# A change to a kernel

A Trainium2 kernel in Tile. Each change is traced through the code before it is run; then its result is given, and at the end why.

## The inputs

From the reference program:

~~~python
D_MODEL = 1024
BATCH = 1
SEQ = 1024
DEPTH = 1
HEAD_DIM = 64
NA_HEADS = 8
NA_WIDTH = NA_HEADS * HEAD_DIM
NA_KH = 8
NA_KW = 16
GRID_W = 64
SWA_Q_HEADS = 8
SWA_KV_HEADS = 2
SWA_WIDTH = SWA_Q_HEADS * HEAD_DIM
SWA_KV_WIDTH = SWA_KV_HEADS * HEAD_DIM
SWA_WINDOW = 128
SWA_BLOCK = 128
ROPE_THETA = 10000.0
MIX_WIDTH = NA_WIDTH + SWA_WIDTH
LN_EPS = 1e-5
MASK_VALUE = -1e30
SECTION_WIDTHS = (NA_WIDTH, NA_WIDTH, NA_WIDTH, NA_WIDTH, SWA_WIDTH, SWA_KV_WIDTH, SWA_KV_WIDTH, SWA_WIDTH)
IN_WIDTH = sum(SECTION_WIDTHS)
SPLIT_POINTS = tuple(sum(SECTION_WIDTHS[:i + 1]) for i in range(len(SECTION_WIDTHS) - 1))
DEEPNORM_ALPHA = (2.0 * DEPTH) ** 0.25
DEEPNORM_BETA = (8.0 * DEPTH) ** -0.25
kernel_name = "hymba_natten_swa_deepnorm_encoder"
_drawn_inputs = setup_inputs
def setup_inputs(seed: int = 0) -> dict:
    key = jax.random.key(seed)
    k_x, k_in, k_rpb, k_sink, k_out, k_g, k_b = jax.random.split(key, 7)
    x = jax.random.normal(k_x, (BATCH, SEQ, D_MODEL), jnp.float32)
    col_scale = jnp.concatenate([
        jnp.ones((2 * NA_WIDTH,), jnp.float32),
        jnp.full((NA_WIDTH,), DEEPNORM_BETA, jnp.float32),
        jnp.ones((NA_WIDTH + SWA_WIDTH + SWA_KV_WIDTH,), jnp.float32),
        jnp.full((SWA_KV_WIDTH,), DEEPNORM_BETA, jnp.float32),
        jnp.ones((SWA_WIDTH,), jnp.float32),
    ])
    w_in = jax.random.normal(k_in, (DEPTH, D_MODEL, IN_WIDTH), jnp.float32) * (D_MODEL ** -0.5) * col_scale
    rel_pos_bias = 0.02 * jax.random.normal(k_rpb, (DEPTH, NA_HEADS, 2 * NA_KH - 1, 2 * NA_KW - 1), jnp.float32)
    sink_logits = 0.5 * jax.random.normal(k_sink, (DEPTH, SWA_Q_HEADS), jnp.float32)
    w_out = jax.random.normal(k_out, (DEPTH, MIX_WIDTH, D_MODEL), jnp.float32) * (MIX_WIDTH ** -0.5) * DEEPNORM_BETA
    ln_gain = 1.0 + 0.02 * jax.random.normal(k_g, (DEPTH, D_MODEL), jnp.float32)
    ln_bias = 0.02 * jax.random.normal(k_b, (DEPTH, D_MODEL), jnp.float32)
    return {"x": x, "w_in": w_in, "rel_pos_bias": rel_pos_bias, "sink_logits": sink_logits,
            "w_out": w_out, "ln_gain": ln_gain, "ln_bias": ln_bias}
def setup_inputs(seed=0):
    import zlib
    import numpy as np
    out = dict(_drawn_inputs(seed))
    spreads = {}
    factors = {'rel_pos_bias': 64.0, 'sink_logits': 64.0, 'ln_gain': 7.316, 'ln_bias': 7.415}
    for name, (base, spread) in spreads.items():
        noise = np.random.default_rng([zlib.crc32(name.encode()), seed]).standard_normal(out[name].shape)
        drawn = base * np.exp(spread * noise) if base else spread * noise
        out[name] = __import__('jax').numpy.asarray(drawn.astype(out[name].dtype))
    for name, factor in factors.items():
        out[name] = (out[name] * factor).astype(out[name].dtype)
    return out
~~~

## The kernel

This version passes the check below. Parts that the changes do not touch are left out, as marked.

~~~python
from contextlib import ExitStack
import concourse.bass as bass
import concourse.tile as tile
from concourse import mybir
from concourse.masks import make_identity
F32 = mybir.dt.float32
F32R = mybir.dt.float32r
F16 = mybir.dt.float16
I32 = mybir.dt.int32
AF = mybir.ActivationFunctionType
ALU = mybir.AluOpType
S = 1024
D = 1024
HD = 64
GW = 64
ROWS = 16
KT = D // 128
ALPHA = 2.0 ** 0.25
# ... lines 19 to 39 stand in the diff
BOFF = (0, NKEY[0], NKEY[0], NKEY[0] + NKEY[1])
BTOT = 2 * (NKEY[0] + NKEY[1] + NKEY[3])
ROPE_PERM = list(range(0, 16)) + list(range(32, 48)) + list(range(16, 32)) + list(range(48, 64))
SWAP = list(range(16, 32)) + list(range(0, 16))
def hybrid_block(ctx, tc, xT, x, wt, wv, wo, bias, sink, gain, lbias, cos, sin, bmask, out):
# ... lines 45 to 51 stand in the diff
    ps2 = ctx.enter_context(tc.tile_pool(name="ps2", bufs=2, space=PS))
    ps1 = ctx.enter_context(tc.tile_pool(name="ps1", bufs=1, space=PS))
    def bank(tag):
        bufs = {"pj": 2, "s": 3, "t": 2, "ot": 1}[tag]
# ... lines 56 to 84 stand in the diff
    class Op:
        def __init__(self, eng, fn, deps, prio):
            self.eng, self.fn, self.deps, self.step = eng, fn, [d for d in deps if d is not None], None
            self.prio, self.born, self.lag = prio, clock["step"], 2 if eng == "sp" else 0
        def emit(self):
            self.fn()
            self.step = -1 if clock["step"] is None else clock["step"]
    def enq(eng, fn, *deps, prio=1):
        op = Op(eng, fn, deps, prio)
        if clock["step"] is None:
            op.emit()
        else:
            queues[eng].append(op)
        return op
    def pop(eng, n, top=1):
        q = queues[eng]
        ready = [op for op in q if op.prio <= top and all(d.step is not None and d.step + d.lag < clock["step"] for d in op.deps)]
        for op in sorted(ready, key=lambda op: op.prio)[:n]:
            q.remove(op)
            op.emit()
    def need(*ops):
        for op in ops:
            if op.step is None:
                need(*op.deps)
                queues[op.eng].remove(op)
                op.emit()
# ... lines 111 to 188 stand in the diff
        live = clock["step"] is not None
        sl = slice(512 * half, 512 * half + 512)
# ... lines 191 to 197 stand in the diff
        o5 = enq(eng, lambda: mul.tensor_add(raw, raw, sw), o3, o4)
        return raw, o1, o5
    def evac(name, half, ps):
        sl = slice(512 * half, 512 * half + 512)
        kind = name.rstrip("0123")
        p = int(name[-1]) if name[-1].isdigit() else 0
        if kind in ("kb", "qb"):
            raw, o1, o5 = rope(ps, half)
            if kind == "kb":
                split_k("b", half, raw, o5)
            else:
                split_q(f"b{p}", half, raw, o5)
            return [o1]
        if kind == "k":
            return split_k(p, half, ps)
        if kind == "q":
            return split_q(p, half, ps)
        e = 4 + p if kind == "zb" else p
# ... lines 216 to 231 stand in the diff
            need(*groups[-2])
        return bank("pj")
    def project(name):
        n = ORDER.index(name)
        w_split(2 * n + 2)
        for half in range(2):
            ps = new_group()
            for k in range(KT):
                if k % 4 == 0:
                    need(w_ops[2 * n + k // 4])
# ... lines 242 to 249 stand in the diff
            groups.append(evac(name, half, ps))
            yield
    fill = []
    def pump_all(names):
        fill.extend(project(n) for n in names)
        pump(10 ** 6)
    def pump(n):
        while n > 0 and fill:
# ... lines 258 to 260 left out
            except StopIteration:
                fill.pop(0)
    with ExitStack() as vctx:
        vp = vctx.enter_context(tc.tile_pool(name="vp", bufs=2))
        vw = vctx.enter_context(tc.tile_pool(name="vw", bufs=1))
        wvh, wvl = [], []
        warm = vp.tile([128, 512], F16, name="warm", bufs=1)
        nc.vector.memset(warm, 0.0)
        ps = bank("ot")
        for _ in range(6):
            nc.tensor.matmul(ps, warm[:, :128], warm, start=True, stop=True)
        def load_x(half, k, cuts=(0, 512)):
            raw = vp.tile([128, 512], F32, tag="xr", name="xraw", bufs=4)
            for a, b in zip(cuts, cuts[1:]):
                nc.sync.dma_start(raw[:, a:b], xT[half, k, :, a:b])
                yield
            for a, b in zip(cuts, cuts[1:]):
                (nc.scalar.copy if len(cuts) == 2 else nc.vector.tensor_copy)(xh[half, k][:, a:b], raw[:, a:b])
                yield
            for a, b in zip(cuts, cuts[1:]):
                nc.vector.tensor_sub(xl[half, k][:, a:b], raw[:, a:b], xh[half, k][:, a:b].bitcast(F32))
                yield
        def load_wv(k, cuts=(0, 640)):
            raw = vp.tile([128, 640], F32, tag="wvr", name="wvraw", bufs=3)
            for a, b in zip(cuts, cuts[1:]):
                nc.sync.dma_start(raw[:, a:b], wv[k, :, a:b])
# ... lines 287 to 289 left out
            wvh.append(h)
            wvl.append(l)
            for a, b in zip(cuts, cuts[1:]):
                nc.scalar.copy(h[:, a:b], raw[:, a:b])
                yield
            for a, b in zip(cuts, cuts[1:]):
                nc.vector.tensor_sub(l[:, a:b], raw[:, a:b], h[:, a:b].bitcast(F32))
                yield
        def interleave(*gens):
            gens = list(gens)
            while gens:
                gens = [g for g in gens if next(g, g) is not g]
        def v_mms(ps, t, a, k, passes=(0, 1, 2)):
            ts = slice(128 * (t % 4), 128 * (t % 4) + 128)
            cs = slice(320 * a, 320 * a + 320)
            for i in passes:
# ... lines 306 to 319 stand in the diff
            first = load_wv(0, (0, 320, 640)), load_x(0, 0, (0, 256, 512))
            for i in (0, 1, 1):
                next(first[i])
            interleave(*first)
            interleave(load_wv(1), load_x(0, 1))
            for k in range(KT):
                if k + 2 < KT:
                    interleave(load_wv(k + 2), load_x(0, k + 2))
# ... lines 328 to 355 stand in the diff
        for i0, i1 in ((0, 4), (4, 5)):
            ps = bank("s")
            for i in range(i0, i1):
                nc.tensor.transpose(ps[:, 128 * (i - i0):128 * (i - i0) + 128], vmax[:, 128 * i:128 * i + 128], identf)
            nc.vector.tensor_reduce(cm[:, i0:i1], ps[:, :128 * (i1 - i0)].rearrange("p (i c) -> p i c", c=128),
                                    axis=mybir.AxisListType.X, op=ALU.max)
        nc.vector.tensor_scalar_max(cm, cm, 2.0 ** -100)
        nc.vector.tensor_scalar(p2.bitcast(I32), cm.bitcast(I32), 0x7F800000, None, op0=ALU.bitwise_and)
        nc.vector.tensor_scalar_mul(ss[:, 1, :], p2, 2.0 ** -14)
        nc.vector.reciprocal(ss[:, 0, :], ss[:, 1, :])
        nc.vector.tensor_scalar_mul(ss[:, 1, :], ss[:, 1, :], 1.0 / PSCALE)
        scr = vw.tile([128, 640], F32, name="scr")
        for i0, i1 in ((0, 4), (4, 5)):
            ps = bank("s")
            for i in range(i0, i1):
                nc.tensor.transpose(ps[:, 128 * (i - i0):128 * (i - i0) + 128],
                                    ss[:, 0, i:i + 1].to_broadcast([128, 128]), identf)
            nc.vector.tensor_copy(scr[:, 128 * i0:128 * i1], ps[:, :128 * (i1 - i0)])
        nc.vector.tensor_copy(vsc[:, 0:4], ss[:, 1, 0:4])
# ... lines 375 to 381 stand in the diff
            nc.vector.tensor_mul(v32[t], v32[t], scr)
            nc.scalar.copy(vt[:, :, 0, :], v3)
            nc.vector.tensor_sub(vt[:, :, 1, :], v3, vt[:, :, 0, :])
            nc.gpsimd.tensor_scalar_mul(vb[:, t], vt[:, 8:10], 1.0)
            nc.sync.dma_start(
                vd[:, 128 * t:128 * t + 128, :].rearrange("q p e -> p q e"),
                vt[:, 0:8].rearrange("p (q h) i e -> p q (h i e)", h=2))
# ... lines 389 to 396 stand in the diff
    def gather_v(p, b):
        w = WINW[b]
        t = ap.tile([128, 4, 256], F16, tag="va", name=f"va{p}_{b}", bufs=5)
        bulk["last"] = bulk["step"]
        nc.sync.dma_start(t[:4 * w], vwin[b][p].rearrange("(g i) (c e) -> (i c) g e", g=4, e=256))
        va[p, b] = t
    def unit_list():
        us = []
        for p in range(4):
            for j in range(2):
                for i in range(8):
                    us.append(("b", p, j, i, i % 2 == 1))
        for p in range(4):
            for j in range(2):
                for b in range(4):
                    for half in range(2):
                        us.append(("a", p, j, (b, half), half == 1))
        return us
    units = unit_list()
    split = [ap.tile([128, 3, 2, 128], F16, name=f"split{i}", bufs=1) for i in range(NSPLIT)]
    sns = [ap.tile([128, 388], F32, name=f"sn{i}", bufs=1) for i in range(2)]
# ... lines 418 to 421 left out
    st = {}
    on = {}
    def geom(u):
        g, p, j, t, _ = u
        if g == "a":
            b, half = t
            w = WINW[b]
            return NKEY[b], [4 * w] * 3
        lo, hi = max(t - 1, 0), min(t + 2, 8)
        return 128 * (hi - lo), [128] * (hi - lo)
    def stage_load(u):
        g, p, j, t, _ = u
        n, _c = geom(u)
        if g == "a":
            b, half = t
            if half == 0 and b != 2:
                bulk["last"] = clock["step"] + 1
# ... lines 439 to 446 stand in the diff
        ps = bank("s")
        if g == "a":
            b, half = t
# ... lines 450 to 456 stand in the diff
            lo = max(t - 1, 0) * 128
            kv = p // 2
            sl = [stks[w, "b", kv][:, lo:lo + n] for w in ("kh", "kl")]
            bias_t = bm[:, 128 if t == 0 else 0:(128 if t == 0 else 0) + n]
            h = 2 * p + j
            init = nsk[:, h:h + 1]
        nc.tensor.matmul(ps[:, :n], q, sl[0], start=True, stop=False)
        nc.tensor.matmul(ps[:, :n], q, sl[1], start=False, stop=True)
        s0 = sns[units.index(u) % 2]
        sn = s0[:, 384 - n:]
# ... lines 467 to 473 stand in the diff
        st[u, "nm"] = nm
    def stage_exp(u):
        n, _c = geom(u)
        m = n + 1 if u[0] == "b" else n
        sn, nm = st.pop((u, "sn")), st.pop((u, "nm"))
        pt = st.pop((u, "ps"))
        k = units.index(u) % 4
        if k == 0:
            st["sm"] = ap.tile([128, 4], F32, tag="sm", name="sm", bufs=4)
        sm = st["sm"]
        st[units.index(u) // 4, "sm"] = sm
        nc.scalar.activation(pt[:, :m], sn[:, :m], AF.Exp, bias=nm, scale=-1.0, accum_out=sm[:, k:k + 1])
        st[u, "p"] = pt
    def stage_tr(u):
        g, p, j, t, _ = u
        n, ch = geom(u)
        pt = st.pop((u, "p"))
        c, m = ch[0], len(ch)
        hl = split[units.index(u) % NSPLIT]
        src = pt[:, :n].rearrange("p (k c) -> p k c", c=c)
        nc.scalar.activation(hl[:, :m, 0, :c], src, AF.Copy, scale=PSCALE)
        nc.vector.scalar_tensor_tensor(hl[:, :m, 1, :c], src, PSCALE, hl[:, :m, 0, :c],
                                       op0=ALU.mult, op1=ALU.subtract)
        tr = ap.tile([128, 6, 128], F16, tag="tr", name="tr", bufs=BH)
        nc.sync.dma_start(tr[:, :2 * m, :], hl[:, :m].rearrange("p k i c -> p (k i c)"), transpose=True)
        st[u, "tr"] = tr
    def quad(q):
        g, p, j, t, _ = units[4 * q]
        return g, p, j, t // 4 if g == "b" else t[0] // 2
    def stage_pv(q):
        ps = st[q, "o"] = bank("t")
        for m in range(4):
            u = units[4 * q + m]
            g, p, j, t, _ = u
            n, ch = geom(u)
            tr = st.pop((u, "tr"))
            c = ch[0]
            mms = []
            for i in range(len(ch)):
                if g == "a":
                    b, half = t
                    v = [va[p, b][:c, i + half, 128 * j + 64 * e:128 * j + 64 * e + 64] for e in range(2)]
# ... lines 516 to 519 left out
            for i, (a, b_) in enumerate(mms):
                nc.tensor.matmul(ps[:, HD * m:HD * m + HD], a, b_, start=(i == 0), stop=(i == len(mms) - 1))
    def stage_on(q):
        g, p, j, h = quad(q)
        ps = st.pop((q, "o"))
        ri = ap.tile([128, 4], F32, tag="ri", name="ri", bufs=4)
        nc.vector.reciprocal(ri, st.pop((q, "sm")))
        if j == 0:
            on[g, p, h] = ap.tile([128, 4, 2, HD], F32, tag="on", name="on", bufs=2)
        nc.vector.tensor_mul(on[g, p, h][:, :, j, :], ps[:, :4 * HD].rearrange("p (m e) -> p m e", e=HD),
                             ri.unsqueeze(2).to_broadcast([128, 4, HD]))
    def stage_ot(q):
# ... lines 532 to 534 left out
        need(*stk_ops.get(f"zb{p}" if g == "b" else f"z{p}", ()))
        ps = bank("ot")
        o = on.pop((g, p, h))
        for i in range(4):
            nc.tensor.transpose(ps[:, 128 * i:128 * i + 128], o[:, i].rearrange("p h e -> p (h e)"), identf)
        if g == "b":
            z = zt[4 + p][:, 512 * h:512 * h + 512]
            nc.vector.scalar_tensor_tensor(z, ps, z_col(4 + p), z, op0=ALU.mult, op1=ALU.mult)
        else:
            for i in range(2):
                b = 2 * h + i
# ... lines 546 to 552 stand in the diff
    def pump_to(u):
        n = 0
        for k, c in enumerate(FILL_N):
            u0, u1 = FILL_AT[k], FILL_AT[k + 1]
            n += int(c * min(max((u - u0) / (u1 - u0), 0), 1))
        pump(n - pumped[0])
# ... lines 559 to 566 stand in the diff
    WO_SEQ = [(e, a) for a in range(2) for e in EO[:4]] + [(e, a) for e in EO[4:] for a in range(2)]
    wo_parts = {}
# ... lines 569 to 582 stand in the diff
            h, l = wo_parts[n]
            eng.tensor_sub(l, wo_raw.pop(n), h.bitcast(F32))
        eng, q = (nc.vector, "dve") if n % 3 == 2 else (nc.gpsimd, "pool")
        hi_eng = "act" if clock["step"] is not None or WO_SEQ[n][1] == 1 else "dve"
        o = enq(hi_eng, hi, load_ops.get(("wo", n)))
        o = enq(q, lo, o)
        wo_ops[n] = o
        if 4 <= n < 7:
# ... lines 591 to 597 stand in the diff
            m_ops[e].append(enq("pool", lambda h=h: nc.gpsimd.tensor_sub(
                ml[e][:, h], zt[e][:, h], mh[e][:, h].bitcast(F32)), o))
    LT, LP = LTT, LPP
    LO = LP + 4
    NU = len(units)
    def out_mms(t, a, ps, es, c=None):
        w = 512 if c is None else 256
        o = 0 if c is None else 256 * c
        ts, cs = slice(128 * t, 128 * t + 128), slice(o, o + w)
        ps = ps[:, o:o + w]
        for e in es:
            n = WO_SEQ.index((e, a))
            if n in wo_ops:
                need(wo_ops[n], *m_ops.get(e, ()))
            woh, wol = wo_parts[n]
            for i, (lh, rh) in enumerate(((mh[e], woh), (mh[e], wol), (ml[e], woh))):
                nc.tensor.matmul(ps, lh[:, ts], rh[:, cs],
                                 start=(e == EO[0] and i == 0), stop=(e == EO[-1] and i == 2))
                yield
    obank = {}
    def out_head(ts, es, tag):
        for t in ts:
            if tag == "pj":
                obank[t, 0] = new_group()
                groups.append([])
            elif tag is not None:
                obank[t, 0] = bank(tag)
        for e in es:
            for t in ts:
                yield from out_mms(t, 0, obank[t, 0], [e])
    def final():
        actx.close()
# ... lines 630 to 640 stand in the diff
                wo_split(n)
        for e in EO[4:]:
            m_split(e, slice(512, S), nc.scalar.copy, nc.vector.tensor_sub)
        gb, bb = zslot("gb"), zslot("bb")
# ... lines 645 to 647 left out
        def x_load(t):
            if t < 8:
                xrs[t] = fp.tile([128, D], F32, tag="xr", name="xr", bufs=NX)
                nc.sync.dma_start(xrs[t], x[t])
        def residual(t, a, ps, c=None):
            if a == 0:
                stats[t] = fp.tile([128, 4, 6], F32, tag="stats", name="stats")
            for k in range(2) if t == 7 and c is None else (c,):
                w = 512 if k is None else 256
                o = 0 if k is None else 256 * k
                xv = xrs[t][:, 512 * a + o:512 * a + o + w]
                nc.vector.scalar_tensor_tensor(xv, xv, ALPHA, ps[:, o:o + w], op0=ALU.mult, op1=ALU.add)
                nc.vector.bn_stats(stats[t][:, a if k is None else 2 * a + k, :], xv)
        def row_stats(t):
            mv = fp.tile([128, 2], F32, tag="mv", name="mv")
            nc.vector.bn_aggr(mv, stats[t][:, :4 if t == 7 else 2, :])
            sd = fp.tile([128, 1], F32, tag="sd", name="sd")
            nc.scalar.activation(sd, mv[:, 1:2], AF.Sqrt, bias=eps)
            return mv, sd
        def row_scale(mv, sd):
            rstd = fp.tile([128, 1], F32, tag="rstd", name="rstd")
            nc.vector.reciprocal(rstd, sd)
            nmr = fp.tile([128, 1], F32, tag="nmr", name="nmr")
            nc.vector.scalar_tensor_tensor(nmr, mv[:, 0:1], -1.0, rstd, op0=ALU.mult, op1=ALU.mult)
            return rstd, nmr
        def norm_last(t):
            ts = slice(128 * t, 128 * t + 128)
            xr = xrs[t]
            mv, sd = row_stats(t)
            h0, h1, h2 = slice(0, 448), slice(448, 736), slice(736, 1024)
            nc.vector.scalar_tensor_tensor(xr[:, h0], xr[:, h0], mv[:, 0:1], gb[:, h0], op0=ALU.subtract, op1=ALU.mult)
            rstd, nmr = row_scale(mv, sd)
            for h in (h2, h1):
                nc.scalar.activation(xr[:, h], xr[:, h], AF.Identity, bias=nmr, scale=rstd)
            nc.vector.scalar_tensor_tensor(xr[:, h0], xr[:, h0], rstd, bb[:, h0], op0=ALU.mult, op1=ALU.add)
            nc.sync.dma_start(out[ts, h0], xr[:, h0])
            for h, eng in ((h2, nc.gpsimd), (h1, nc.vector)):
                eng.tensor_mul(xr[:, h], xr[:, h], gb[:, h])
                eng.tensor_add(xr[:, h], xr[:, h], bb[:, h])
            nc.sync.dma_start(out[ts, h1], xr[:, h1])
            nc.scalar.dma_start(out[ts, h2], xr[:, h2])
        def norm(t):
            ts = slice(128 * t, 128 * t + 128)
            xr = xrs[t]
            mv, sd = row_stats(t)
# ... lines 693 to 703 left out
        def finish(t, a, ps):
            residual(t, a, ps)
            halves.setdefault(t, set()).add(a)
            for n in range(normed[0], t + 1):
                if n < 7 and len(halves.get(n, ())) == 2:
# ... lines 709 to 712 left out
        for t, tag in ((0, "t"), (1, "t"), (2, "ot")):
            obank[t, 1] = bank(tag)
            list(out_mms(t, 1, obank[t, 1], EO[:4]))
        for e in EO[4:]:
            for t, a in sorted(obank):
                list(out_mms(t, a, obank[t, a], [e]))
                if e == EO[-1]:
                    finish(t, a, obank[t, a])
        tags = iter(("pj", "t", "pj", "t", "s", "ot", "s", "s"))
        for t, a in ((3, 1), (4, 1), (5, 0), (5, 1), (6, 0), (6, 1)):
            ps = bank(next(tags))
            list(out_mms(t, a, ps, EO))
            finish(t, a, ps)
        ps = bank(next(tags))
        list(out_mms(7, 0, ps, EO))
        residual(7, 0, ps)
        for c in range(2):
            ps = bank(next(tags) if c == 0 else "pj")
            list(out_mms(7, 1, ps, EO, c))
            residual(7, 1, ps, c)
        norm_last(7)
    fill.extend((out_head((0,), EO[:3], "pj"), out_head((1,), EO[:3], "pj"),
                 out_head((0, 1), EO[3:4], None), out_head((2,), EO[:4], "s"),
                 out_head((3, 4), EO[:4], "s")))
    clock["step"] = 0
    with tc.manual_schedule():
        for i in range(-LD, NU + LO):
# ... lines 740 to 743 left out
            clock["step"] = i
            per, h = divmod(i, 16)
            bulk["step"] = i
            if i in VA_AT:
# ... lines 748 to 754 stand in the diff
            if i in M_AT:
                m_queue(4 + M_AT.index(i))
            if bulk["last"] != i or (queues["sp"] and i - queues["sp"][0].born > 2):
                pop("sp", 1 if i < WO_LD[4] else 3)
            if i < NU:
                u = units[i]
                if u[3] in (0, (0, 0)) and u[2] == 0:
                    need(*stk_ops[f"b{u[1]}" if u[0] == "b" else u[1]])
# ... lines 763 to 768 left out
            if i > Z3_END:
                pop("dve", 1, 0)
# ... lines 771 to 779 left out
            pop("dve", ND if i < M_AT[1] else 2)
            if i < NU:
                stage_exp(units[i])
            pop("act", NA if i < M_AT[0] else 2)
            pop("pool", NP)
            pump_to(i + 1)
        pump(10 ** 6)
        need(*[op for q in queues.values() for op in q])
        clock["step"] = None
        final()
def _host(inputs):
# ... lines 791 to 795 left out
    arr["xT"] = np.ascontiguousarray(x.T.reshape(8, 128, 2, 512).transpose(2, 0, 1, 3))
# ... lines 797 to 811 left out
    bt = np.full((8, 128, BTOT), NEG, np.float32)
    rr, cc = np.divmod(np.arange(128), 16)
    for half in range(2):
# ... lines 815 to 828 left out
    inv = (10000.0 ** (-np.arange(0, 64, 2).astype(np.float64) / 64)).astype(np.float32)
# ... lines 830 to 832 left out
    sg = np.tile(np.repeat([-1.0, 1.0], 16), 2)
    arr["cos"] = np.tile(c[f], (2, 1)).astype(np.float32)
    arr["sin"] = np.tile(s[f] * sg[:, None], (2, 1)).astype(np.float32)
# ... lines 836 to 839 left out
def kernel(**inputs):
# ... lines 841 to 845 left out
    for name in _NAMES:
        a = host[name]
        arrays[f"in_{name}"] = a
        args.append(nc.dram_tensor(f"in_{name}", a.shape, mybir.dt.from_np(a.dtype), kind="ExternalInput").ap())
# ... lines 850 to 854 left out
~~~

## The check

Each version is built for the chip and then run in the instruction-level simulator with its race detector on. The run must end, and the outputs must be finite and agree with the reference within bounds. A version can fail by a data race, a semaphore race, a deadlock, NaN or inf, wrong values, a read of memory that it has not written, or a refusal by the build. The simulator fills memory that was never written with NaN and refuses most reads of bytes that still belong to an earlier tile. Tile gives a tile its slot at its first write; tiles of one tag take their slots in the order in which the code first writes them, while other ready work may be reordered; a deadlock over slots is found when the kernel is built. The race detector takes semaphore waits and drains, with what follows from them, as order. Queue order serves between TensorE's matmuls and transposes, except in the row-tile case below; on another engine it does not order a compute instruction's write after an earlier compute instruction's read, whatever the distance. It also counts as data races, when nothing orders them, two engines on one PSUM bank and 32-partition quadrant, reads included; two matmuls from different row tiles of one tiling mode into one bank and quadrant; and two Pool instructions in which different Q7 cores both read or both write the same 16 partitions, the cores being counted from each operand's start partition. A wait on an engine's compute instruction covers its earlier compute instructions. Most reads of SBUF or PSUM bytes last written under another tensor's name are refused, padding included.

## Change 1, to the kernel above

~~~diff
--- before.py
+++ after.py
@@ -19,21 +19,23 @@
 EPS = 1e-5
 NEG = -1e30
 PSCALE = 2.0 ** 14
+QSCALE = 2.0 ** -23
 LTT, LPP, BP, BH, BR, ND, NA, NX, F1 = 1, 5, 2, 7, 3, 1, 1, 6, 0.2
 NSPLIT, NP = 4, 2
 ORDER = ["zb0", "z0", "zb1", "kb", "qb0", "z1", "qb1", "zb2", "qb2", "k0", "qb3", "zb3", "q0", "k1", "q1",
          "k2", "q2", "z2", "k3", "q3", "z3"]
 NPRO = 6
+NG0 = 4
 FILL = ORDER[NPRO:]
 FILL_AT = [0, 8, 17, 25, 33, 41, 49, 57, 66, 74, 81, 89, 97, 105, 112, 121, 123.5, 126, 128, 131, 136]
-ZTAG = {"z3": "zv", "zb3": "zc", "z2": "zs"}
+ZTAG = {"z3": "zv", "zb3": "zc", "z2": "zs", "zb1": "zd", "zb2": "ze"}
 X1AT = 4
 Z3_END = 119
 VA_AT = [50, 53, 56, 59]
-WO_TAG = ("wr", "wr", "wr", "wh", "wl", "wh", "wl", "wh", "wl")
-M_AT = [105, 112, 115, 120]
-WO_AT = [115, 116, 117, 122, 132, 132, 133, 133]
-WO_LD = [111, 112, 113, 115, 129, 129, 130, 130, 131, 132, 132, 133, 133]
+WO_TAG = ("wr", "wr", "wr", "wr", "wor", "wor", "raw", "raw", "raw")
+M_AT = [105, 112, 118, 120]
+WO_AT = [67, 71, 75, 79, 132, 132, 133, 133]
+WO_LD = [60, 61, 70, 74, 129, 129, 130, 130, 131, 132, 132, 133, 133]
 WIN0 = (0, 8, 24, 40)
 WINW = (24, 32, 32, 24)
 NKEY = tuple(12 * w for w in WINW)
@@ -45,7 +47,7 @@
     nc = tc.nc
     PS = bass.MemoryType.PSUM
     const = ctx.enter_context(tc.tile_pool(name="const", bufs=1))
-    big = ctx.enter_context(tc.tile_pool(name="big", bufs=32))
+    big = ctx.enter_context(tc.tile_pool(name="big", bufs=16))
     wp = ctx.enter_context(tc.tile_pool(name="wp", bufs=3))
     zp = ctx.enter_context(tc.tile_pool(name="zp", bufs=1))
     dram = ctx.enter_context(tc.tile_pool(name="dram", bufs=1, space=bass.MemoryType.DRAM))
@@ -56,29 +58,34 @@
         return (ps1 if bufs == 1 else ps2).tile([128, 512], F32, tag=tag, name=f"ps_{tag}", bufs=bufs)
     vd = dram.tile([4, S, 256], F16, name="vd")
     vwin = [dram.tile([4, ROWS, WINW[b] * 256], F16, name=f"vwin{b}") for b in range(4)]
-    def half_tile(name):
-        return big.tile([128, 512], F32R, tag="big", name=name)
-    xh, xl = {}, {}
+    def pair_tile(name):
+        return big.tile([128, 2, 512], F32R, tag="big", name=name)
+    xh, xl, x16h, x16l = {}, {}, {}, {}
     for half in range(2):
         for k in range(KT):
-            xh[half, k] = half_tile(f"xh{half}{k}")
-            xl[half, k] = half_tile(f"xl{half}{k}")
+            t = pair_tile(f"x{half}{k}")
+            xh[half, k], xl[half, k] = t[:, 0, :], t[:, 1, :]
     zt = {}
     def zslot(name, tag="z"):
-        return zp.tile([128, S], F32, tag=tag, name=name, bufs=5 if tag == "z" else 1)
+        return zp.tile([128, S], F32, tag=tag, name=name, bufs=3 if tag == "z" else 1)
     identf = const.tile([128, 128], F32, name="identf")
     make_identity(nc, identf)
     vb = zp.tile([128, 8, 2, 2, HD], F16, tag="zv", name="vb", bufs=1)
     vsc = const.tile([128, 6], F32, name="vsc")
-    vsch = const.tile([128, 6], F32, name="vsch")
+    vscb = const.tile([128, 6], F32, name="vscb")
+    sc = const.tile([128, 3], F32, name="sc")
+    rs = const.tile([128, 3], F32, name="rs")
+    inv = const.tile([128, 2, 2], F32, name="inv")
+    sg = const.tile([128, 2], F32, name="sg")
+    rsg = const.tile([128, 1], F32, name="rsg")
     bm = const.tile([128, 384], F32, name="bm")
     sk = const.tile([128, 8], F32, name="sk")
     nsk = const.tile([128, 8], F32, name="nsk")
     raws, parts, tiles = {}, {}, {}
     def stk(kind):
         if kind == "q":
-            return tiles["kq"].tile([128, S], F32R, tag="qs", name="qs", bufs=4)
-        return tiles["kq"].tile([128, S], F32R, tag="ks", name="ks", bufs=8)
+            return tiles["kq"].tile([128, S], F16, tag="qs", name="qs", bufs=4)
+        return tiles["kq"].tile([128, S], F16, tag="ks", name="ks", bufs=8)
     ENG = ("act", "dve", "pool", "sp")
     queues = {e: [] for e in ENG}
     clock = {"step": None}
@@ -111,78 +118,74 @@
     NH = 2 * len(ORDER)
     def w_load(m):
         if m < NH:
-            raw = wp.tile([128, 4, 128], F32, tag="wr", name=f"wr{m}", bufs=3)
+            raw = wp.tile([128, 4, 128], F32, tag="wr", name=f"wr{m}", bufs=4)
             nc.sync.dma_start(raw, wt[m // 2, m % 2])
             raws[m] = raw
     def w_split(m):
         if m >= NH:
             return
         def hi():
-            h = wp.tile([128, 4, 128], F32R, tag="wh", name=f"wh{m}")
-            l = wp.tile([128, 4, 128], F32R, tag="wl", name=f"wl{m}")
+            h = wp.tile([128, 4, 128], F16, tag="wh", name=f"wh{m}")
+            l = wp.tile([128, 4, 128], F16, tag="wl", name=f"wl{m}")
             parts[m] = (h, l)
-            nc.scalar.copy(h, raws[m])
+            nc.scalar.activation(h, raws[m], AF.Copy, scale=scale)
         def lo():
             h, l = parts[m]
-            nc.gpsimd.tensor_sub(l, raws.pop(m), h.bitcast(F32))
+            raw = raws.pop(m)
+            nc.gpsimd.tensor_scalar(raw, raw, scale, 1.0, op0=ALU.mult, op1=ALU.mult)
+            nc.gpsimd.tensor_sub(l, raw, h)
+        g = 1 if m < 2 * NG0 else 2
+        scale = sc[:, g:g + 1]
         o = enq("act", hi, load_ops.get(("w", m)))
         o = enq("pool", lo, o)
         w_ops[m] = o
-        load_ops["w", m + 3] = enq("sp", lambda: w_load(m + 3), o)
+        load_ops["w", m + 4] = enq("sp", lambda: w_load(m + 4), o)
     w_ops, stk_ops, load_ops = {}, {}, {}
     stks = {}
+    def own(kind, p, j):
+        if (kind, p, j) not in stks:
+            stks[kind, p, j] = stk(kind)
+        return stks[kind, p, j]
+    def split_hl(h, l, src, scaled):
+        def hi():
+            if scaled:
+                nc.scalar.activation(h(), src, AF.Copy, scale=QSCALE)
+            else:
+                nc.scalar.copy(h(), src)
+        def lo():
+            if scaled:
+                nc.vector.scalar_tensor_tensor(l(), src, QSCALE, h(), op0=ALU.mult, op1=ALU.subtract)
+            else:
+                nc.vector.tensor_sub(l(), src, h())
+        return hi, lo
     def split_q(p, half, src, dep=None):
         sl = slice(512 * half, 512 * half + 512)
-        grid = not isinstance(p, str)
         ops = []
-        def aps(j):
-            if ("q", p, j) not in stks:
-                stks["q", p, j] = stk("q")
-            t = stks["q", p, j]
-            a, o = slice(64 * j, 64 * j + 64), slice(64 - 64 * j, 128 - 64 * j)
-            if grid:
-                hi, lo = (t[r, sl].rearrange("p (b r c) -> p r b c", b=4, r=8) for r in (a, o))
-                return hi, lo, src[a].rearrange("p (r b c) -> p r b c", b=4, r=8)
-            return t[a, sl], t[o, sl], src[a]
-        def hi(j):
-            h, l, v = aps(j)
-            nc.scalar.copy(h, v)
-        def lo(j):
-            h, l, v = aps(j)
-            nc.vector.tensor_sub(l, v, h.bitcast(F32))
         prio = 0 if dep is None else 1
         for j in range(2):
-            o = enq("act", lambda j=j: hi(j), dep, prio=prio)
-            ops.append(enq("dve", lambda j=j: lo(j), o, prio=prio))
+            a, o = slice(64 * j, 64 * j + 64), slice(64 - 64 * j, 128 - 64 * j)
+            hi, lo = split_hl(lambda j=j, a=a: own("q", p, j)[a, sl], lambda j=j, o=o: own("q", p, j)[o, sl],
+                              src[a], dep is None)
+            o1 = enq("act", hi, dep, prio=prio)
+            ops.append(enq("dve", lo, o1, prio=prio))
         stk_ops.setdefault(p, []).extend(ops)
         return ops
     def split_k(p, half, src, dep=None):
         sl = slice(512 * half, 512 * half + 512)
         ops, dup = [], []
-        def aps(j):
-            if ("kh", p, j) not in stks:
-                stks["kh", p, j] = stk("kh")
-                stks["kl", p, j] = stk("kl")
-            return (stks["kh", p, j], stks["kl", p, j],
-                    slice(64 * j, 64 * j + 64), slice(64 - 64 * j, 128 - 64 * j))
-        def hi(j):
-            h, l, a, o = aps(j)
-            nc.scalar.activation(h[a, sl], src[a], AF.Copy, scale=0.125)
-        def lo(j):
-            h, l, a, o = aps(j)
-            nc.vector.scalar_tensor_tensor(l[a, sl], src[a], 0.125, h[a, sl].bitcast(F32),
-                                           op0=ALU.mult, op1=ALU.subtract)
-        def dup_(j, w):
-            h, l, a, o = aps(j)
-            t = (h, l)[w]
-            nc.gpsimd.tensor_copy(t[o, sl], t[a, sl])
         prio = 0 if dep is None else 1
         for j in range(2):
-            o1 = enq("act", lambda j=j: hi(j), dep, prio=prio)
-            o2 = enq("dve", lambda j=j: lo(j), o1, prio=prio)
+            a, o = slice(64 * j, 64 * j + 64), slice(64 - 64 * j, 128 - 64 * j)
+            hi, lo = split_hl(lambda j=j, a=a: own("kh", p, j)[a, sl], lambda j=j, a=a: own("kl", p, j)[a, sl],
+                              src[a], dep is None)
+            def dup_(w, j=j, a=a, o=o):
+                t = own(w, p, j)
+                nc.gpsimd.tensor_copy(t[o, sl], t[a, sl])
+            o1 = enq("act", hi, dep, prio=prio)
+            o2 = enq("dve", lo, o1, prio=prio)
             ops.append(o2)
-            dup.append(enq("pool", lambda j=j: dup_(j, 0), o1))
-            dup.append(enq("pool", lambda j=j: dup_(j, 1), o2))
+            dup.append(enq("pool", lambda d=dup_: d("kh"), o1))
+            dup.append(enq("pool", lambda d=dup_: d("kl"), o2))
         stk_ops.setdefault(p, []).extend(dup)
         return ops
     def rope(ps, half):
@@ -191,7 +194,7 @@
         eng, mul = ("pool", nc.gpsimd) if live else ("dve", nc.vector)
         raw = tiles["ap"].tile([128, 512], F32, tag="va", name="rp_raw", bufs=5)
         sw = tiles["ap"].tile([128, 512], F32, tag="va", name="rp_sw", bufs=5)
-        o1 = enq("act", lambda: nc.scalar.copy(raw, ps), prio=0)
+        o1 = enq("act", lambda: nc.scalar.activation(raw, ps, AF.Copy, scale=QSCALE), prio=0)
         o2 = enq("dve", lambda: nc.vector.stream_shuffle(sw, raw, SWAP), o1)
         o3 = enq(eng, lambda: mul.tensor_mul(raw, raw, tiles["cos"][:, sl]), o2)
         o4 = enq(eng, lambda: mul.tensor_mul(sw, sw, tiles["sin"][:, sl]), o2)
@@ -216,16 +219,16 @@
         if half == 0:
             zt[e] = zslot(f"z{e}", ZTAG.get(name, "z"))
         if name in ORDER[:3]:
-            nc.scalar.activation(zt[e][:, sl], ps, AF.Silu)
+            nc.scalar.activation(zt[e][:, sl], ps, AF.Silu, scale=inv[:, 0, 0:1])
             return []
-        o = enq("act", lambda: nc.scalar.activation(zt[e][:, sl], ps, AF.Tanh, scale=0.5), prio=0)
+        o = enq("act", lambda: nc.scalar.activation(zt[e][:, sl], ps, AF.Tanh, scale=inv[:, 1, 1:2]), prio=0)
         o2 = enq("dve", lambda: nc.vector.scalar_tensor_tensor(
             zt[e][:, sl], zt[e][:, sl], 1.0, ps, op0=ALU.add, op1=ALU.mult), o, prio=0)
         stk_ops.setdefault(name, []).append(o2)
         return [o2]
     def z_col(e):
         c = e if e < 4 else 4 + (e - 4) // 2
-        return (vsc if e in (4, 0, 5) else vsch)[:, c:c + 1]
+        return (vsc if e in (4, 0, 5) else vscb)[:, c:c + 1]
     groups = []
     def new_group():
         if len(groups) >= 2:
@@ -242,8 +245,11 @@
                 h, l = parts[2 * n + k // 4]
                 if half == 1 and k == 4:
                     w_split(2 * n + 3)
-                for i, (a, b) in enumerate(((h, xh), (h, xl), (l, xh))):
-                    nc.tensor.matmul(ps, a[:, k % 4, :], b[half, k],
+                for i, (a, b) in enumerate(((h, x16h), (h, x16l), (l, x16h))):
+                    mv = b[half, k]
+                    if name[0] == "q" and name[1] != "b":
+                        mv = mv.rearrange("p (r b c) -> p b r c", b=4, r=8)
+                    nc.tensor.matmul(ps, a[:, k % 4, :], mv,
                                      start=(k == 0 and i == 0), stop=(k == KT - 1 and i == 2))
                     if not (k == KT - 1 and i == 2):
                         yield
@@ -306,14 +312,69 @@
                 lh, rh = ((xh, wvh), (xl, wvh), (xh, wvl))[i]
                 nc.tensor.matmul(ps[:, :320], lh[t // 4, k][:, ts], rh[k][:, cs],
                                  start=(k == 0 and i == 0), stop=(k == KT - 1 and i == 2))
+        AXX = mybir.AxisListType.X
+        xm = const.tile([128, 16], F32, name="xm")
+        wm = [const.tile([128, n], F32, name=f"wm{n}") for n in (2 * NG0, NH - 2 * NG0)]
+        gm = const.tile([128, 3], F32, name="gm")
+        def x_max(half, k):
+            i = 8 * half + k
+            nc.vector.tensor_reduce(xm[:, i:i + 1], xh[half, k].bitcast(F32), axis=AXX, op=ALU.max,
+                                    apply_absolute_value=True)
+        scans = {}
+        def scan_load(m):
+            scans[m] = vp.tile([128, 512], F32, tag="xr", name="wscan", bufs=4)
+            nc.sync.dma_start(scans[m], wt[m // 2, m % 2].rearrange("p k c -> p (k c)"))
+        def scan(m):
+            g = 0 if m < 2 * NG0 else 1
+            i, t = m - 2 * NG0 * g, scans.pop(m)
+            nc.scalar.activation(t, t, AF.Abs, accum_out=wm[g][:, i:i + 1])
+        def chain(i, src, tag):
+            g = gm[:, i:i + 1]
+            nc.vector.tensor_reduce(g, src, axis=AXX, op=ALU.max)
+            ps = bank(tag)
+            nc.tensor.transpose(ps[:, :128], g.to_broadcast([128, 128]), identf)
+            nc.vector.tensor_reduce(g, ps[:, :128], axis=AXX, op=ALU.max)
+            nc.vector.tensor_scalar_max(g, g, 2.0 ** -16)
+            nc.vector.tensor_scalar(g.bitcast(I32), g.bitcast(I32), 0x7F800000, None, op0=ALU.bitwise_and)
+            nc.vector.tensor_scalar_mul(rs[:, i:i + 1], g, 2.0 ** -14)
+            nc.vector.reciprocal(sc[:, i:i + 1], rs[:, i:i + 1])
+            if i > 0:
+                for c, f in ((0, 1.0), (1, 0.5)):
+                    nc.vector.tensor_scalar(inv[:, i - 1, c:c + 1], rs[:, i:i + 1], rs[:, 0:1], f,
+                                            op0=ALU.mult, op1=ALU.mult)
+        x2raw = {}
+        x2 = [(h, k) for h in range(2) for k in range(KT)]
+        def x2_load(j):
+            if j < len(x2):
+                x2raw[j] = vp.tile([128, 512], F32, tag="xr", name="xraw2", bufs=4)
+                nc.sync.dma_start(x2raw[j], xT[x2[j]])
+        def x16_part(j):
+            half, k = x2[j]
+            raw = x2raw.pop(j)
+            if k % 2 == 0:
+                t = big.tile([128, 2, 2, 512], F16, tag="big", name=f"xf{half}{k}")
+                for i in range(2):
+                    x16h[half, k + i], x16l[half, k + i] = t[:, i, 0, :], t[:, i, 1, :]
+            h, l = x16h[half, k], x16l[half, k]
+            nc.scalar.activation(h, raw, AF.Copy, scale=sc[:, 0:1])
+            if k in (1, 3, 5):
+                nc.gpsimd.tensor_scalar(raw, raw, sc[:, 0:1], 1.0, op0=ALU.mult, op1=ALU.mult)
+                nc.gpsimd.tensor_sub(l, raw, h)
+            else:
+                nc.vector.scalar_tensor_tensor(l, raw, sc[:, 0:1], h, op0=ALU.mult, op1=ALU.subtract)
         v32 = [vw.tile([128, 640], F32, name=f"v32_{t}") for t in range(8)]
         vmax = vw.tile([128, 640], F32, name="vmax")
         nc.vector.memset(vmax, 0.0)
         def v_out(ps, t, a):
             cs = slice(320 * a, 320 * a + 320)
             nc.scalar.copy(v32[t][:, cs], ps[:, :320])
-            nc.vector.scalar_tensor_tensor(vmax[:, cs], v32[t][:, cs], -1.0, vmax[:, cs], op0=ALU.mult, op1=ALU.max)
-            nc.vector.tensor_max(vmax[:, cs], vmax[:, cs], v32[t][:, cs])
+            maxima.append((t, cs))
+        maxima = []
+        def v_max(n):
+            for t, cs in maxima[:n]:
+                nc.vector.scalar_tensor_tensor(vmax[:, cs], v32[t][:, cs], -1.0, vmax[:, cs], op0=ALU.mult, op1=ALU.max)
+                nc.vector.tensor_max(vmax[:, cs], vmax[:, cs], v32[t][:, cs])
+            del maxima[:n]
         tags = ("pj", "pj", "s", "s", "t", "t", "s", "ot")
         banks = [bank(t) for t in tags]
         with tc.manual_schedule():
@@ -328,28 +389,61 @@
                 if k >= X1AT:
                     interleave(load_x(1, 2 * (k - X1AT)))
                     interleave(load_x(1, 2 * (k - X1AT) + 1))
+                    x_max(0, k - X1AT)
                 for ps in ([0], [1], [2]) if k == 0 else ([0, 1, 2],):
                     for a in range(2):
                         for t in range(4):
                             v_mms(banks[2 * t + a], t, a, k, ps)
-            for m in range(3):
-                w_load(m)
-            w_split(0)
-            w_split(1)
-            for nm, src, tag in (("cos", cos, "zc"), ("sin", sin, "zs")):
-                tiles[nm] = zslot(nm, tag)
-                nc.sync.dma_start(tiles[nm], src)
             nc.sync.dma_start(bm, bmask)
             nc.sync.dma_start(sk, sink)
-            nc.vector.tensor_scalar_mul(nsk, sk, -1.0)
+            for m in range(4):
+                scan_load(m)
             for i in range(8):
                 v_out(banks[i], i // 2, i % 2)
+            for k in range(4, KT):
+                x_max(0, k)
+            for k in range(KT):
+                x_max(1, k)
             for i in range(8):
                 ps = bank(tags[i])
                 for k in range(KT):
                     v_mms(ps, 4 + i // 2, i % 2, k)
                 v_out(ps, 4 + i // 2, i % 2)
+                if i < 2:
+                    for m in range(4 * i, 4 * i + 4):
+                        scan(m)
+                        if i == 0:
+                            scan_load(m + 4)
+                        else:
+                            x2_load(m - 4)
+                if i == 1:
+                    chain(0, xm, "ot")
+                if 2 <= i < 6:
+                    for j in range(4 * (i - 2), 4 * (i - 2) + 4):
+                        x16_part(j)
+                        x2_load(j + 4)
+                if i == 2:
+                    for m in range(4):
+                        w_load(m)
+                if i == 3:
+                    chain(1, wm[0], "ot")
+                if i == 4:
+                    w_split(0)
+                    w_split(1)
+                if i == 5:
+                    for nm, src, tag in (("cos", cos, "zc"), ("sin", sin, "zs")):
+                        tiles[nm] = zslot(nm, tag)
+                        nc.sync.dma_start(tiles[nm], src)
+                    nc.vector.tensor_scalar_mul(nsk, sk, -1.0)
+                if i > 1:
+                    v_max(3)
+        for m in range(2 * NG0, 2 * NG0 + 4):
+            scan_load(m)
         pump_all(["zb0"])
+        for m in range(2 * NG0, NH):
+            scan(m)
+            if m + 4 < NH:
+                scan_load(m + 4)
         cm = vw.tile([128, 5], F32, name="cm")
         p2 = vw.tile([128, 5], F32, name="p2")
         ss = vw.tile([128, 2, 5], F32, name="ss")
@@ -375,7 +469,6 @@
         for j in range(2):
             for d in range(2):
                 nc.vector.tensor_copy(vsc[64 * d:64 * d + 64, 4 + j:5 + j], ss[64 * j:64 * j + 64, 1, 4:5])
-        nc.vector.tensor_scalar_mul(vsch, vsc, 0.5)
         for t in range(8):
             vt = vp.tile([128, 10, 2, HD], F16, tag="vt", name=f"vt{t}", bufs=3)
             v3 = v32[t].rearrange("p (h e) -> p h e", e=HD)
@@ -389,8 +482,9 @@
         for b in range(4):
             nc.sync.dma_start(vwin[b], vd.rearrange("q (r c) e -> q r (c e)", c=GW)[
                 :, :, 256 * WIN0[b]:256 * (WIN0[b] + WINW[b])])
-    tiles["kq"] = ctx.enter_context(tc.tile_pool(name="kq", bufs=4, reuse_waits="tile"))
+    rawp = ctx.enter_context(tc.tile_pool(name="rawp", bufs=3, reuse_waits="tile"))
     actx = ExitStack()
+    tiles["kq"] = actx.enter_context(tc.tile_pool(name="kq", bufs=4, reuse_waits="tile"))
     ap = actx.enter_context(tc.tile_pool(name="ap", bufs=3, reuse_waits="tile"))
     tiles["ap"] = ap
     va = {}
@@ -439,8 +533,11 @@
                 bt = ap.tile([128, 2, 384], F32, tag="bs", name="bias", bufs=BR)
                 o = 2 * BOFF[b]
                 nc.sync.dma_start(bt[:, :, :n], bias[2 * p + j, :, o:o + 2 * n].rearrange("p (h n) -> p h n", h=2))
-                st["bias"] = bt
-            st[u, "b"] = st["bias"][:, half, :n]
+                bv = bt[:, :, :n]
+                op = enq("pool", lambda: nc.gpsimd.tensor_scalar(bv, bv, rsg, -1.0, op0=ALU.mult, op1=ALU.mult),
+                         prio=0)
+                st["bias"] = bt, op
+            st[u, "b"] = st["bias"][0][:, half, :n], st["bias"][1]
     def stage_qk(u):
         g, p, j, t, _ = u
         n, _c = geom(u)
@@ -450,7 +547,8 @@
             q = stks["q", p, j][:, 512 * half + 128 * b:512 * half + 128 * b + 128]
             sl = [stks[w, p, j].rearrange("p (r c) -> p r c", c=GW)[
                 :, 4 * half:4 * half + 12, WIN0[b]:WIN0[b] + WINW[b]] for w in ("kh", "kl")]
-            bias_t = st.pop((u, "b"))
+            bias_t, op = st.pop((u, "b"))
+            need(op)
             init = 3e38
         else:
             q = stks["q", f"b{p}", j][:, 128 * t:128 * t + 128]
@@ -467,7 +565,8 @@
         if g == "b" and t < 2:
             nc.vector.tensor_copy(s0[:, 384:385], nsk[:, h:h + 1])
         nm = ap.tile([128, 1], F32, tag="nm", name="nm", bufs=6)
-        nc.vector.tensor_tensor_reduce(sn[:, :n], ps[:, :n], bias_t, -1.0, init,
+        c = 0 if g == "b" else 1
+        nc.vector.tensor_tensor_reduce(sn[:, :n], ps[:, :n], bias_t, sg[:, c:c + 1], init,
                                        op0=ALU.add, op1=ALU.min, accum_out=nm)
         st[u, "sn"] = sn
         st[u, "ps"] = ps
@@ -546,7 +645,14 @@
                 z = zt[p].rearrange("p (r c) -> p r c", c=GW)[:, :, 16 * b:16 * b + 16]
                 src = ps[:, 256 * i:256 * i + 256].rearrange("p (r c) -> p r c", c=16)
                 nc.vector.scalar_tensor_tensor(z, src, z_col(p), z, op0=ALU.mult, op1=ALU.mult)
-    pump_all(ORDER[1:NPRO])
+    pump_all(ORDER[1:NG0])
+    chain(2, wm[1], "ot")
+    nc.vector.tensor_scalar(vscb, vsc, inv[:, 1, 1:2], None, op0=ALU.mult)
+    for c in range(2):
+        nc.vector.tensor_scalar(sg[:, c:c + 1], inv[:, c, 0:1], inv[:, 1, 0:1], -0.125 / QSCALE ** 2,
+                                op0=ALU.mult, op1=ALU.mult)
+    nc.vector.reciprocal(rsg, sg[:, 1:2])
+    pump_all(ORDER[NG0:NPRO])
     fill.extend(project(n) for n in FILL)
     FILL_N = [48] * len(FILL) + [9, 9, 6, 12, 24]
     pumped = [0]
@@ -559,8 +665,9 @@
         pumped[0] = max(n, pumped[0])
     mh, ml = {}, {}
     EO = (4, 5, 6, 7, 0, 1, 2, 3)
-    def m_alloc(e, pair):
-        mh[e], ml[e] = (stk(pair) for _ in range(2))
+    def m_alloc(e, pool):
+        tag, bufs = ("big", 16) if pool is big else ("m", 8)
+        mh[e], ml[e] = (pool.tile([128, S], F32R, tag=tag, name=f"m{e}", bufs=bufs) for _ in range(2))
     def m_split(e, sl, hi, lo):
         hi(mh[e][:, sl], zt[e][:, sl])
         lo(ml[e][:, sl], zt[e][:, sl], mh[e][:, sl].bitcast(F32))
@@ -569,14 +676,22 @@
     wo_raw = {}
     def wo_load(n):
         if n < 16:
-            raw = wp.tile([128, 512], F32, tag=WO_TAG[n % 9], name=f"wor{n}", bufs=3)
+            tag = "wor" if n < 4 else WO_TAG[(n - 4) % 9]
+            pool, bufs = (rawp, 3) if tag == "raw" else (wp, {"wr": 4, "wor": 2}[tag])
+            raw = pool.tile([128, 512], F32, tag=tag, name=f"wor{n}", bufs=bufs)
             e, a = WO_SEQ[n]
             nc.sync.dma_start(raw, wo[e, :, 512 * a:512 * a + 512])
             wo_raw[n] = raw
     wo_ops = {}
     def wo_split(n):
         def hi():
-            wo_parts[n] = [half_tile(f"wo{w}{n}") for w in "hl"]
+            if n < 8:
+                t = pair_tile(f"wo{n}")
+            elif n < 13:
+                t = tiles["fp"].tile([128, 2, 512], F32R, tag="wo", name=f"wo{n}", bufs=5)
+            else:
+                t = zp.tile([128, 2, 512], F32R, tag=("zc", "zd", "ze")[n - 13], name=f"wo{n}", bufs=1)
+            wo_parts[n] = [t[:, 0, :], t[:, 1, :]]
             copy = nc.scalar.copy if hi_eng == "act" else nc.vector.tensor_copy
             copy(wo_parts[n][0], wo_raw[n])
         def lo():
@@ -591,7 +706,7 @@
             load_ops["wo", n + 9] = enq("sp", lambda: wo_load(n + 9), o)
     m_ops = {}
     def m_queue(e):
-        m_alloc(e, "q" if e == 6 else "k")
+        m_alloc(e, big)
         m_ops[e] = []
         for h in (slice(0, 512), slice(512, S)):
             o = enq("act", lambda h=h: nc.scalar.copy(mh[e][:, h], zt[e][:, h]))
@@ -630,11 +745,9 @@
         fp = ctx.enter_context(tc.tile_pool(name="fp", bufs=2, reuse_waits="tile"))
         eps = fp.tile([128, 1], F32, name="eps", bufs=1)
         nc.vector.memset(eps, EPS)
-        m_alloc(0, "k")
-        m_alloc(1, "q")
-        for e in (2, 3):
-            mh[e] = fp.tile([128, S], F32R, name=f"mh{e}", bufs=1)
-            ml[e] = fp.tile([128, S], F32R, name=f"ml{e}", bufs=1)
+        tiles["fp"] = fp
+        for e in EO[4:]:
+            m_alloc(e, fp)
         for e in EO[4:]:
             m_split(e, slice(0, 512), nc.scalar.copy, nc.vector.tensor_sub)
             for n in (WO_SEQ.index((e, 0)), WO_SEQ.index((e, 1))):
@@ -748,7 +861,7 @@
                 gather_v(0, VA_AT.index(i))
             for n in range(len(WO_LD)):
                 if WO_LD[n] == i:
-                    load_ops["wo", n] = enq("sp", lambda n=n: wo_load(n), w_ops.get(NH - 3 + n), wo_ops.get(n - 9))
+                    load_ops["wo", n] = enq("sp", lambda n=n: wo_load(n), w_ops.get(NH - 8 + n) if 4 <= n < 8 else None, wo_ops.get(n - 2 if n < 4 else n - 9))
             for n in range(len(WO_AT)):
                 if WO_AT[n] == i:
                     wo_split(n)
~~~

### Trace

1. The diff, hunk by hunk.
 - Constants: `QSCALE`, `NG0 = 4`, new z tags `zd`/`ze`, and new `M_AT`, `WO_AT`, `WO_LD` and `WO_TAG`.
 - Pools: `big` goes from 32 to 16 slots, with pair tiles of 4 KiB per partition. The z tag drops to 3 slots. `sc`, `rs`, `inv`, `sg`, `rsg` and `vscb` are added in `const`. The q/k tiles become F16.
 - `w_load`/`w_split`: `wr` has 4 slots, the parts are F16, and they are scaled by `sc[:, g:g + 1]`.
 - `split_q`, `split_k` and `rope`: F16 splits with `QSCALE`. The grid order moves to the matmul's moving operand.
 - z evacuation: scales taken from `inv`; `z_col` uses `vscb`.
 - V phase: `x_max`, `scan`, `chain`, `x2_load`, `x16_part` and `v_max` are added.
 - Bias: multiplied by `-rsg` on Pool. The QK reduce takes `sg[:, c:c+1]` as its scale.
 - Prologue: `pump_all` is cut at `NG0`, with `chain(2, ...)` between the pieces.
 - Tail: `m_alloc` and the wo buffers use `big`, `fp` and the z tags.

2. `big` slots. 16 pair tiles hold x (2 x 512 x 4 B = 4096 B). `x16_part` allocates one F16 [128,2,2,512] tile, also 4096 B, when `k % 2 == 0`, so 8 tiles. Does the first one, at i=2, wait for something that comes later? Half-0 x tiles are last read by `v_mms` for t 0..3 and by `x_max(0, k)`, and both are issued before the i=2 block. The second pass reads `lh[t // 4, k]` with t//4 = 1, so half 1 only. No cycle.

3. `xr` ring of 4. `scan_load(0..3)` fills it. At i=0, `scan(0..3)` frees each slot before `scan_load(4..7)`. At i=1, `scan(4..7)` is followed by `x2_load(0..3)`. At i=2..5, four parts each are followed by `x2_load(j + 4)`, which stops at j=16. After the block, m=8..11 are loaded and then each `scan(m)` precedes `scan_load(m + 4)` up to m=41. The ring closes.

4. `v_max`. Sixteen entries are appended to `maxima`. Calls at i=2..7 take 3 each, 18 in all, so every entry is consumed before `cm` is formed.

5. Scale arithmetic. `chain` gives g = 2^e, rs = 2^(e-14) and sc = 2^(14-e), so x·sc stays below 2^15 and fits F16. `wm` holds sums of absolute values, an upper bound on the maximum. `sg[:, 0]` multiplies `inv[:, 0, 0]` (kb, ORDER index 3) by `inv[:, 1, 0]` (qb, index 4 and up). `sg[:, 1]` uses `inv[:, 1, 0]` twice. The bias times `-rsg`, then times `sg`, gives -bias, the same sign as before. Consistent.

6. q ordering. The moving operand is `"p (r b c) -> p b r c"` with b=4, r=8, c=16. PSUM columns then come out as (b r c), the order `512 * half + 128 * b` expects in `stage_qk`. Agreed.

7. Now each `sc` column: who writes it before its first read? Column 0 is written by `chain(0, xm, "ot")` at i=1 and first read by `x16_part` at i=2. Column 1 is written by `chain(1, wm[0], "ot")` at i=3 and first read by `w_split(0)` at i=4. Both are in order.

8. Column 2 is written only in `chain(2, wm[1], "ot")`, which stands after `pump_all(ORDER[1:NG0])`. Does any split with g=2 come before it? The rule is `g = 1 if m < 2 * NG0 else 2`, so m=8 is the first with g=2. `project(name)` runs ahead by one name: it begins with `w_split(2 * n + 2)` and calls `w_split(2 * n + 3)` at half 1, k=4.
 - zb0, n=0: m=2, 3, column 1.
 - z0, n=1: m=4, 5, column 1.
 - zb1, n=2: m=6, 7, column 1.
 - kb, n=3: m=8, 9, column 2.
 `ORDER[1:NG0]` is z0, zb1, kb, so kb belongs to the first `pump_all`.

9. Could that split be deferred past `chain(2)`? `enq` runs `if clock["step"] is None: op.emit()`. The clock starts as `{"step": None}` and becomes 0 only just before the main loop. So `nc.scalar.activation(h, raws[8], AF.Copy, scale=scale)` is issued at once, with `scale = sc[:, 2:3]`. Pool's `tensor_scalar(raw, raw, scale, 1.0, ...)` follows with the same operand. `pump_all` pumps 10**6 steps, which drains kb fully, before the line holding `chain(2, ...)`.

10. Could Tile move the write ahead of the read? Its dependencies follow code order, so the later write of column 2 is a write after that read and has to wait for it. `sc` is in `const`, with one slot and no earlier tenant in its pool. Columns 0 and 1 gave the tile its slot, but the four bytes per partition of column 2 have no writer yet. The simulator holds NaN there. The scale operand is a per-partition `[128,1]` pointer, which the Trainium skill's ScalarE page describes as applied in the affine step, so it is really consumed. `h` for m=8 would depend on those bytes, and with it every qb0 score.

11. Remaining places. `inv[:, 0, 0:1]` for the Silu of zb0, z0 and zb1 comes from `chain(1)`, earlier. `inv[:, 1, 1:2]` is first used by z1, which is in FILL, after `chain(2)`. `vscb`, `sg` and `rsg` are written before the loop.

12. `big` in the loop: 8 x16 tiles, 4 wo pairs by step 79, and 2 m tiles each at 105 and 112 make 16. The next, at 118, needs half-0 x16 tiles, whose last reader is half 0 of z3, pumped from 112 to 121 and about half done by 116.5. Four slots free up for 118 and 120.

13. The legality of a pointer as the scale of `tensor_tensor_reduce` is not stated by the Trainium skill. In the b case both scalars (`sg`, `nsk`) share one dtype, F32, as its VectorE page requires of two pointer scalars. Nothing printed shows a refusal.

14. Weighing: the read of `sc[:, 2:3]` by the splits of m=8 and m=9 precedes its only write in every schedule, and it comes before the main loop. Nothing else traced fails earlier. The forecast is a read of never-written memory.

Verdict before the run: it reads memory that it has not written, or goes out of bounds (chance of passing: 4 in 100).

### Result

The version read memory that it had not written, or went out of bounds.

~~~text
RuntimeError: Attempt to read data for sbuf tensor sc_104 (id: 26) accessed memory that's uninitialized
~~~

## Trying a fix

Steps 8 to 10 found it: `sc_104` is `sc`, and the unwritten bytes are column 2, read by the splits of m=8 and 9. Those are qb0's weights, split while kb is projected, so `chain(2, ...)` must precede kb, not follow it; `NG0` as group border is right.

~~~diff
--- before.py
+++ after.py
@@ -646,5 +646,5 @@
                 src = ps[:, 256 * i:256 * i + 256].rearrange("p (r c) -> p r c", c=16)
                 nc.vector.scalar_tensor_tensor(z, src, z_col(p), z, op0=ALU.mult, op1=ALU.mult)
-    pump_all(ORDER[1:NG0])
+    pump_all(ORDER[1:NG0 - 1])
     chain(2, wm[1], "ot")
     nc.vector.tensor_scalar(vscb, vsc, inv[:, 1, 1:2], None, op0=ALU.mult)
@@ -653,5 +653,5 @@
                                 op0=ALU.mult, op1=ALU.mult)
     nc.vector.reciprocal(rsg, sg[:, 1:2])
-    pump_all(ORDER[NG0:NPRO])
+    pump_all(ORDER[NG0 - 1:NPRO])
     fill.extend(project(n) for n in FILL)
     FILL_N = [48] * len(FILL) + [9, 9, 6, 12, 24]
~~~

The first piece now pumps z0 and zb1, which split m=4 to 7 with column 1. All scans are already issued, so `chain(2)` has its input and writes column 2 before kb splits m=8. kb itself keeps m=6 and 7. No tile or buffer is added; only one use of bank "ot" moves. The build and the V phase likely passed already. What remains is a fault hidden in the loop: a race, the pointer scale of the reduce, or F16 accuracy. Chance of passing: 82 in 100.

The patched version passed the check.

The pass confirms that column 2 of `sc` is written before it is read, and within the check it also clears the forecast's races, pointer scale and accuracy. It does not single out which instruction made the failing read, and the patched version was not run on a chip. The patch cures the fault and keeps all of the change's parts.

## Why change 1 failed

The rule is that, with few exceptions, an operand in SBUF or PSUM, a pointer scale included, needs the bytes it reads to be written earlier in code order: Tile orders conflicting accesses as the code gives them, so a later write cannot serve an earlier read. The message gives the tensor and the unwritten read; the column and the order come from the code. Before the change the splits were safe because `nc.scalar.copy(h, raws[m])` took no scale and needed only the loaded half-matrix.

On a chip (not run) qb0's weights would be scaled by whatever SBUF held, while `sg` and `rsg` assume the true `rs[:, 2:3]`. By the code, results would be wrong.

The trace in hindsight. Steps 8 and 9 decided it, and step 10 followed them to unwritten bytes. Recounted: eight x16 tiles, 42 half-matrices, 18 takes for 16 `maxima` entries, and 8 + 4 + 4 = 16 `big` slots all hold. Step 11 is false in "z1, which is in FILL": z1 is index 5 and `NPRO = 6`, so in the failing version it stands in `pump_all(ORDER[NG0:NPRO])`, still after `chain(2)`. Its "first used by z1" is false too: the `vscb` line, right after `chain(2)`, reads `inv[:, 1, 1:2]` before z1 does. The patched version, which keeps the new `big` counts and the pointer scale of `tensor_tensor_reduce`, settles the doubts of steps 12 and 13 within the check, its build included.

To carry over. When a change makes a prefetched stage depend on a computed scale, find the first index that uses each scale column, subtract the prefetch distance, and check that the writer stands before that earlier stage in code order.
